# A change to a kernel

A Trainium2 kernel in raw Bass for eight cores. Each change is traced through the code before it is run; then its result is given, and at the end why.

## The inputs

From the reference program:

~~~python
D_MODEL = 2048
BATCH = 8
SEQ = 2048
DEPTH = 2
N_A_LAYERS = DEPTH // 2
N_B_LAYERS = DEPTH - N_A_LAYERS
NH_A = 8
DK_A = D_MODEL // 2 // NH_A
DV_A = D_MODEL // NH_A
QK_A = NH_A * DK_A
V_A = NH_A * DV_A
CONV_A = 4
CHUNK = 64
A_IN_COLS = 2 * QK_A + 3 * V_A + 2 * NH_A
NH_B = 16
DH_B = 128
W_B = NH_B * DH_B
QBLOCK = 128
ALPHA = (2.0 * DEPTH) ** 0.25
BETA = (8.0 * DEPTH) ** -0.25
LN_EPS = 1e-5
kernel_name = "yoco_mlstm_stickbreaking_hybrid"
def setup_inputs(seed: int = 0) -> dict:
    key = jax.random.key(seed)
    ks = jax.random.split(key, 16)
    f32 = jnp.float32
    nrm = lambda k, shape: jax.random.normal(k, shape, f32)
    x = nrm(ks[0], (BATCH, SEQ, D_MODEL))
    a_w_in = nrm(ks[1], (N_A_LAYERS, D_MODEL, A_IN_COLS)) * D_MODEL ** -0.5
    i_bias = 0.1 * nrm(ks[2], (N_A_LAYERS, NH_A))
    f_bias = jnp.linspace(3.0, 6.0, NH_A, dtype=f32)[None, :] + 0.1 * nrm(ks[3], (N_A_LAYERS, NH_A))
    a_gate_b = jnp.concatenate([i_bias, f_bias], axis=-1)
    a_conv_w = nrm(ks[4], (N_A_LAYERS, CONV_A, 2 * QK_A)) * CONV_A ** -0.5
    a_conv_b = 0.01 * nrm(ks[5], (N_A_LAYERS, 2 * QK_A))
    a_head_g = 1.0 + 0.02 * nrm(ks[6], (N_A_LAYERS, V_A))
    a_w_out = nrm(ks[7], (N_A_LAYERS, V_A, D_MODEL)) * (V_A ** -0.5) * BETA
    a_ln_g = 1.0 + 0.02 * nrm(ks[8], (N_A_LAYERS, D_MODEL))
    a_ln_b = 0.02 * nrm(ks[9], (N_A_LAYERS, D_MODEL))
    kv_w = nrm(ks[10], (D_MODEL, 2 * W_B)) * D_MODEL ** -0.5
    b_w_in = nrm(ks[11], (N_B_LAYERS, D_MODEL, 2 * W_B)) * D_MODEL ** -0.5
    b_w_out = nrm(ks[12], (N_B_LAYERS, W_B, D_MODEL)) * (W_B ** -0.5) * BETA
    b_ln_g = 1.0 + 0.02 * nrm(ks[13], (N_B_LAYERS, D_MODEL))
    b_ln_b = 0.02 * nrm(ks[14], (N_B_LAYERS, D_MODEL))
    return {"x": x, "a_w_in": a_w_in, "a_gate_b": a_gate_b, "a_conv_w": a_conv_w, "a_conv_b": a_conv_b,
            "a_head_g": a_head_g, "a_w_out": a_w_out, "a_ln_g": a_ln_g, "a_ln_b": a_ln_b,
            "kv_w": kv_w, "b_w_in": b_w_in, "b_w_out": b_w_out, "b_ln_g": b_ln_g, "b_ln_b": b_ln_b}
~~~

## The kernel

This version passes the check below. Parts that the changes do not touch are left out, as marked.

~~~python
import contextlib
import math
import numpy as np
import concourse.bass as bass
import concourse.mybir as mybir
from concourse.bass_utils import run_bass_kernel_spmd
F32 = mybir.dt.float32
BF16 = mybir.dt.bfloat16
AF = mybir.ActivationFunctionType
ALU = mybir.AluOpType
AX = mybir.AxisListType
S = 2048
D = 2048
KC = 16
NT = 16
NH_A = 8
NH_B = 16
NI = NH_A * NT
ALPHA = (2.0 * 2) ** 0.25
LN_EPS = 1e-5
SCALE = 128.0 ** -0.5
LAST = NH_B - 1
NR = 44
WV_COLS = [slice(0, 256 * KC)] + [slice(256 * KC + 2048 * q, 256 * KC + 2048 * q + 2048) for q in range(4)]
X0 = [(None, None, q) for q in range(4)]
FIRST = [(0, 0, None), X0[0]] + [(u, 0, None) for u in (1, 2, 3)] + [X0[1]] + [(u, 4, None) for u in range(4)]
FIRST += [X0[2], (0, 8, None), (1, 8, None), X0[3], (2, 8, None), (3, 8, None)]
ENGINES = ("pe", "act", "dve", "pool", "sp")
def qk_unit(b):
    if b < 16:
        return b % 4 // 2, b // 4, b % 2
    return b // 8, b % 8 // 2, b % 2
def qk_bank(b):
    return (3, 4, 6, 7)[b % 4] if b < 16 else 3 + b % 2
PROLOGUE = [(8, 2), (8, 3)]
def u_slot(b):
    h, tb, kind = qk_unit(b)
    base = 4 if h == 1 else 0
    return base + kind + 2 * (tb % 2), base + kind + 2 * ((tb + 1) % 2)
def u_before(b):
    return -1 if b < 8 else b - 8 if b < 16 else b - 8 if b < 18 else -1 if b < 20 else b - 4
def acc_slot(b):
    return b % 4 if b < 16 else b % 2
def acc_before(b):
    return b - 4 if b < 16 else b - 2
def qk_number(h, tb, kind):
    return 4 * tb + 2 * h + kind if h < 2 else 8 * h + 2 * tb + kind
OA = [(t, nb) for nb in range(4) for t in range(3)]
OA += [(t, nb) for t in range(3, NT - 2) for nb in range(4)]
OA += [(t, nb) for nb in range(4) for t in (NT - 2, NT - 1)]
OA_AT = {x: n for n, x in enumerate(OA)}
def ax_slot(t):
    return 0 if t == 0 else t + 3 if t < 4 else (t - 3) % 4
def ax_before(t):
    return max([x for x in range(t) if ax_slot(x) == ax_slot(t)] + [-1])
def ax_loads(t):
    return sum(ax_slot(x) == ax_slot(t) for x in range(t + 1))
def pj_unit(n):
    h, r = n // 16, n % 16
    if h == LAST:
        return h, (0, 1, 3, 2)[r % 4], r // 4
    return (h, r % 4, r // 4) if h == 0 else (h, r // 4, r % 4)
def pj_number(h, kind, tb):
    if h == LAST:
        return 16 * h + 4 * tb + (0, 1, 3, 2)[kind]
    return 16 * h + (4 * tb + kind if h == 0 else 4 * kind + tb)
PJ_Z = [n for n in range(16 * NH_B) if pj_unit(n)[1] == 3]
PJ_Z_AT = {n: m for m, n in enumerate(PJ_Z)}
BLOCKS = [(h, gq, j) for h in range(NH_B) for gq in range(4) for j in range(4)]
def block_size(k):
    return 4 * BLOCKS[k][1] + BLOCKS[k][2] + 1
def block_chunks(k):
    return [(max(0, b - 4), b) for b in range(block_size(k), 0, -4)]
CHUNKS = [(k, ci) for k in range(len(BLOCKS)) for ci in range(len(block_chunks(k)))]
CHUNK_AT = {x: c for c, x in enumerate(CHUNKS)}
PIECES = [(k, ci) for k in range(len(BLOCKS)) for ci in range(0, len(block_chunks(k)), 2)]
PIECE_AT = {x: p for p, x in enumerate(PIECES)}
def chunks_to(k):
    return CHUNK_AT[k, len(block_chunks(k)) - 1] + 1
def pieces_to(k):
    return PIECE_AT[k, (len(block_chunks(k)) - 1) // 2 * 2] + 1
def ring(sizes, limit):
    at, over, pos = [], [], 0
    for i, n in enumerate(sizes):
        if pos + n > limit(i):
            pos = 0
        at.append(pos)
        over.append(max([q for q in range(i) if at[q] < pos + n and pos < at[q] + sizes[q]] + [-1]))
        pos += n
    return at, over
AA_POS, AA_OVER = ring([block_size(k) for k in range(len(BLOCKS))], lambda i: 32)
G_POS, G_OVER = ring([4 * (g % 4) + 4 for g in range(4 * NH_B)], lambda g: NR if g < 56 else 28)
MG_DIRECT = (4 * NH_B - 8, 4 * NH_B - 4)
MG_FREE = max(g for g in range(4 * NH_B) if G_POS[g] + 4 * (g % 4) + 4 > 28)
OB = [(t, nb) for nb in range(4) for t in range(3)] + [(t, nb) for t in range(3, NT) for nb in range(4)]
OB_AT = {x: n for n, x in enumerate(OB)}
def timetable():
    row = {e: [] for e in ENGINES}
    def put(e, t, step, i=0):
        row[e].append((t, step, i))
    qk_end = {}
    t = 9.0
    for tb in range(4):
        if tb == 0:
            for t, u, c, c1 in ((12, 0, 0, 4), (13, 1, 0, 4), (14, 2, 0, 4), (15, 3, 0, 4), (18, 0, 4, 8), (19, 1, 4, 8),
                                (20, 2, 4, 8), (21, 3, 4, 8), (24.9, 0, 8, 12), (26.4, 1, 8, 12), (29, 0, 12, 16),
                                (30, 1, 12, 16), (31, 2, 8, 16), (33, 3, 8, 16)):
                put("pe", t, "qks", (tb, u, c, c1))
                t += 0.217 * (c1 - c)
                qk_end[u] = t
                if u == 3 and c < 8 or u == 1 and c == 12:
                    put("pe", t, "gate", (0, c - c % 8 if c == 12 else c, c1))
            continue
        w = 4 if tb == 1 else 8
        for c in range(0, KC, w):
            if tb == 3 and c == 8:
                put("pe", t, "gate", (3, 0, 16))
                t += 1.9
                t_gate = t
            for u in range(4):
                if tb == 3 and (c, u) in PROLOGUE:
                    put("pe", t, "pro", PROLOGUE.index((c, u)))
                    t += 0.4
                put("pe", t, "qks", (tb, u, c, c + w))
                t += w * 0.2165
                qk_end[4 * tb + u] = t
        if tb < 3:
            put("pe", t, "gate", (tb, 0, 16))
            t += 1.9
    put("dve", t_gate + 0.2, "pd", 0)
    put("act", t_gate + 0.6, "pa", 0)
    put("dve", t_gate + 4.1, "pd", 1)
    put("dve", t_gate + 6.2, "pd", 2)
    put("dve", t_gate + 8.6, "pd", 3)
    put("dve", t_gate + 9.0, "pd", 4)
    put("dve", t_gate + 12.4, "pd", 5)
    put("act", t_gate + 12.9, "pa", 1)
    pst, prec, pv, poz = {}, {}, {}, {}
    put("pe", t, "pro", 2)
    t += 0.4
    put("pe", t, "v", (0, 0, 16))
    t += 16 * 0.11
    pv[0] = max(t, t_gate + 13.2)
    put("pe", t, "oz", (0, 0, 8))
    t += 8 * 0.217
    put("pe", t, "pro", 3)
    t += 0.4
    put("pe", t, "oz", (1, 0, 7))
    t += 7 * 0.217
    put("pe", t, "v", (1, 0, 16))
    t = max(t, pv[0] + 0.8) + 16 * 0.11
    pv[1] = t
    put("pe", t, "oz", (0, 8, 16))
    t += 8 * 0.217
    poz[0] = t
    for i in range(1, NI):
        if i == 1:
            for x in (0, 1):
                put("pe", t, "st", x)
                t += 0.06
                pst[x] = t
            put("pe", t, "oz", (i, 7, 11))
            t += 4 * 0.217
            put("pe", t, "rec", 0)
            t += 0.33
            prec[0] = t
            put("pe", t, "oz", (i, 11, 15))
            t += 4 * 0.217
            put("pe", t, "rec", 1)
            t += 0.33
            prec[1] = t
            put("pe", t, "oz", (i, 15, 16))
            t += 0.217
            poz[1] = t
            continue
        put("pe", t, "v", (i, 0, 9))
        t += 9 * 0.11
        put("pe", t, "st", i)
        pst[i] = t + 0.1
        t += 0.06
        put("pe", t, "v", (i, 9, 16))
        t += 7 * 0.11
        pv[i] = t
        put("pe", t, "oz", (i, 0, 7))
        t += 7 * 0.217
        put("pe", t, "rec", i)
        t += 0.33
        prec[i] = t
        put("pe", t, "oz", (i, 7, 16))
        t += 9 * 0.217
        poz[i] = t
        h = i // 16 + 1
        if 2 <= h < NH_A and i % 2:
            b = 8 * h + i % 16 // 2
            put("pe", t, "qk", b)
            t += 16 * 0.217
            qk_end[b] = t
    tap, qt = {-1: 0}, {-4: 0, -3: 0, -2: 0, -1: 0}
    for b in range(8 * NH_A):
        h, tb, kind = qk_unit(b)
        e = qk_end[b]
        if tb:
            put("act", e + 0.1, "pad", b)
        elif h > 1:
            put("pool", e - 1.5, "pad", b)
        put("act", e + 0.15, "u", b)
        a = max(e + 0.7, qt[acc_before(b)] + 1.3)
        put("act", a, "acc", b)
        s = max(a + 0.85, tap[b - 1] + 2.35)
        for k in range(3):
            put("dve", s + 0.78 * k, "tap", (b, k))
        tap[b] = s
        put("act", s + 2.5, "sig", b)
        qt[b] = s + 3.2
        put("pool", qt[b], "qt", b)
        if kind:
            put("sp", qt[b] + 1.4, "kn", b)
    hb = {}
    for i in range(NI):
        put("act", pv[i] + 0.1, "vx", i)
        put("act", poz[i] + 0.1, "sg", i)
        put("dve", poz[i] + 0.8, "t1", i)
        put("pool", poz[i] + 1.3, "gg", i)
        put("dve", pst[i] + 0.1, "stm", i)
        put("dve", prec[i] + 0.2, "c32", i)
        if i % 16 < 15:
            put("act", prec[i] + 0.8, "cb", i + 1)
        s = max(poz[i] + 1.0, prec[i] + 0.3)
        put("dve", s, "rca", i)
        put("pool", s + 1.6, "pow", i)
        put("dve", max(poz[i] + 2.1, s + 1.65), "hn", i)
        hb[i] = max(poz[i] + 2.1, s + 1.65) + 0.6
        put("dve", hb[i], "hb", i)
        put("sp", hb[i] + 0.6, "ma", i)
    put("pool", 0.0, "first")
    put("pool", 0.1, "const")
    for h in range(2, NH_A):
        w = qk_end[15] + 0.2 if h == 2 else poz[16 * (h - 2)] + 4.0
        put("pool", w, "wq", 2 * h)
        put("pool", w + 0.01, "wq", 2 * h + 1)
    put("pool", qt[15] + 1.5, "wv", 1)
    for h in range(2, NH_A):
        put("pool", poz[16 * (h - 1) - 1] + 1.5, "wv", h)
    for k in range(80):
        put("pool", poz[math.ceil(6 + 1.25 * k)] + 3.0, "cast", k)
    for tb in range(4):
        put("pool", poz[16 * 7 + 4 * tb + 3] + 2.0, "awo", tb)
    t += 0.5
    done = {}
    po = {}
    behind = []
    for n, (tile, nb) in enumerate(OA):
        if n < 12 and n % 3 == 0:
            t = max(t, hb[112 + 2] + 6.0)
        put("pe", t, "oa", n)
        t += 16 * 0.2165
        po[n] = t
# ... lines 258 to 270 left out
    for tile in range(NT):
# ... lines 272 to 274 left out
        if prev < 0:
            s = qt[63] + 1.0 if tile == 0 else poz[111] + 1.0 if tile < 4 else hb[127] + 0.7
        else:
            s = done[prev] + 5.0
# ... lines 279 to 297 left out
    def z_ready():
        if c == len(CHUNKS):
            return math.inf
        k = CHUNKS[c][0]
        if AA_OVER[k] >= 0 and AA_OVER[k] not in tt_end:
            return math.inf
        h, gq, _ = BLOCKS[k]
        r = max(evd.get(pj_number(h, k, tb), math.inf) for k in (0, 1) for tb in range(gq + 1)) + 1.0
        if c == 0:
            r = max(r, done[15] + 3.0)
        return max(r, scan_end[c - 5] + 1.6 if c > 4 else 0)
    def transposes():
        nonlocal sp_free
        while held and (G_OVER[held[0] // 4] < 0 or G_OVER[held[0] // 4] in av_end):
            k = held.pop(0)
            s = max(sub_end[k] + 0.1, sp_free, av_end.get(G_OVER[k // 4], 0) + 0.1)
            put("sp", s, "tt", k)
            sp_free = s + 1.3
            tt_end[k] = s + 2.0 + 0.25 * block_size(k)
    def output_group():
        nonlocal t, ob
        put("pe", t, "ob", ob)
        t += 16 * 0.217
        s = max(t + 0.1, res_at.get(ob - 1, 0) + 1.4, xa_at() + 8.0 if ob < 12 else 0)
        put("dve", s, "resb", ob)
        late = min(1.0, max(0, clk["dve"] - s))
        clk["dve"] = max(clk["dve"], s) + 1.4
        res_at[ob], ob_end[ob] = s, s + 0.7 + late
        ob += 1
    def xa_at():
        return max(evd[pj_number(LAST, 3, 3)], av_end.get(59, 0)) + 0.5
    def av_ready():
        if g == 4 * NH_B or 4 * g + 3 not in tt_end:
            return math.inf
        h, gq = g // 4, g % 4
        r = max([tt_end[4 * g + 3]] + [vvd.get((h, tb), math.inf) for tb in range(gq + 1)])
        r = max(r, evd.get(pj_number(h, 3, gq), math.inf))
        return max(r + {59: 6.0, 60: 6.0, 62: 12.0, 63: 10.0}.get(g, 4.0), st_end.get(g - 1, 0) + 0.9)
# ... lines 336 to 412 left out
    behind = []
    for m, (tile, nb) in enumerate(OB):
        e = max(ob_end[m], res_at[m] - 0.1)
        if nb == 3:
# ... lines 417 to 450 left out
def build():
    nc = bass.Bass("TRN2", target_bir_lowering=False)
    dt_in = lambda name, shape: nc.dram_tensor(name, shape, F32, kind="ExternalInput").ap()
# ... lines 454 to 469 left out
    y_out = nc.dram_tensor("y", [S, D], F32, kind="ExternalOutput").ap()
    internal = lambda name, shape: nc.dram_tensor(name, shape, BF16, kind="Internal").ap()
# ... lines 472 to 476 left out
    with contextlib.ExitStack() as es:
        sb = lambda name, shape, dt: es.enter_context(nc.sbuf_tensor(name, shape, dt))
        sem = lambda name: es.enter_context(nc.semaphore(name))
        sems = lambda name, n: [sem(f"{name}{i}") for i in range(n)]
        REG = {"X": sb("REGX", [128, 32768], BF16), "H": sb("REGH", [128, 32768], BF16), "W": sb("REGW", [128, 39168], BF16)}
        def tile(reg, off, shape, dt):
            n = math.prod(shape) * (2 if dt is F32 else 1)
            o = int(off * 512)
            v = REG[reg][:, o:o + n]
            if dt is F32:
                v = v.bitcast(F32)
            if len(shape) == 2:
                v = v.rearrange("p (a b) -> p a b", a=shape[0])
            elif len(shape) == 3:
                v = v.rearrange("p (a b c) -> p a b c", a=shape[0], b=shape[1])
            return v
        ID32 = sb("ID32", [128, 128], F32)
        ONE32 = sb("ONE32", [128, 128], F32)
        MASKC = sb("MASKC", [128, 128], F32)
        MASKL = sb("MASKL", [128, 128], F32)
        PRT = sb("PRT", [128, 80], F32)
        SM = sb("SM", [128, 4], F32)
        BNS = sb("BNS", [128, 6, 4, 6], F32)
        BST = sb("BST", [128, 2, 6], F32)
        BMVB = sb("BMVB", [128, 4, 4], F32)
        PSA = es.enter_context(nc.psum_tensor("PSA", [128, 4096], F32))
        PS = [PSA[:, i * 512:(i + 1) * 512] for i in range(8)]
        V, G, A_, P_, SP = nc.vector, nc.gpsimd, nc.scalar, nc.tensor, nc.sync
        XT = [tile("X", 16 * i, [KC, 512], BF16) for i in range(4)]
        WQ = [tile("H", 4 * i, [KC, 128], BF16) for i in range(4)]
        WV = [tile("H", 16 + 24 * i, [KC * 768], BF16) for i in range(2)]
        WVV = [w[:, 0:256 * KC].rearrange("p (c n) -> p c n", c=KC) for w in WV]
        WVG = [w[:, 256 * KC:].rearrange("p (c n) -> p c n", c=KC) for w in WV]
# ... lines 510 to 512 left out
        KN = [tile("W", woff[i] + 8, [NT, 128], BF16) for i in range(2)]
        ACC = [tile("W", 12 + 2 * i, [512], F32) for i in range(2)]
        SIG = [tile("W", 16 + 2 * i, [512], F32) for i in range(2)]
        ACC += [tile("H", 48.5 + 2 * i, [512], F32) for i in range(2)]
        SIG += [tile("H", 52.5 + 2 * i, [512], F32) for i in range(2)]
        U = [tile("W", 20 + 2.0625 * i, [528], F32) for i in range(4)]
        U += [tile("H", 40 + 2.0625 * i, [528], F32) for i in range(4)]
        o = 40.5
        def wt(kb, shape, dt):
            nonlocal o
            o += kb
            return tile("W", o - kb, shape, dt)
        VX = [wt(0.515625, [264], BF16) for i in range(4)]
        SG = [wt(2, [512], F32) for i in range(2)]
        T1 = [wt(1, [256], F32) for i in range(2)]
        GG = [wt(1, [256], F32) for i in range(3)]
        HN = [wt(1, [256], F32) for i in range(2)]
        HB = [wt(0.5, [256], BF16) for i in range(8)]
        CB = [wt(0.515625, [264], BF16) for i in range(2)]
        C32 = wt(1.03125, [264], F32)
        STM = [wt(0.25, [128], BF16) for i in range(3)]
        HG = wt(8, [2048], F32)
        WW, FL, DB, GI, SPF, BP, AL, TMP, TRIU = [wt(0.5, [128], F32) for _ in range(9)]
        ROW = wt(2, [4, 128], F32)
        MROW = wt(0.5625, [144], F32)
        GB = wt(0.0625, [16], F32)
        WG = wt(0.5, [KC, 16], BF16)
        SST = wt(0.125, [2, 16], F32)
        assert o <= 76.5, o
        MGA = [tile("W", 4 * i, [KC, 128], BF16) for i in range(4)]
        AX_ = [tile("W", 16 + 8 * i, [2048], F32) for i in range(4)] + [tile("H", 16 + 8 * i, [2048], F32) for i in range(3)]
        LGA = [tile("W", 48, [2048], F32), tile("W", 60, [2048], F32)]
        XB = [tile("W", 68 + 4 * i, [2048], BF16) for i in range(2)]
        X1 = [tile("H", 16 * tb, [KC, 512], BF16) for tb in range(4)]
        WSA = tile("X", 0, [4, KC * 128], BF16)
        WS = [WSA[:, i, :].rearrange("p (c n) -> p c n", c=KC) for i in range(4)]
        TT = tile("X", 16, [NR, 512], BF16)
        QK = [tile("W", 32 * i, [2, S], BF16) for i in range(2)]
        QTs, KTs = [q[:, 0, :] for q in QK], [q[:, 1, :] for q in QK]
        VTZ = tile("W", 8, [2048], F32)
        VT = VTZ[:, 0:1024].bitcast(BF16)
        TZ = [VTZ[:, 1024:1536], VTZ[:, 1536:2048]]
        VVs = [tile("W", 16 + 4 * i, [NT, 128], BF16) for i in range(2)]
        SZs = [tile("W", 24 + 16 * i, [S], F32) for i in range(2)]
        AA = tile("W", 48, [2 * S], BF16)
        STT = tile("W", 56, [2, 512], BF16)
        MK = tile("W", 58, [1024], BF16)
        RR = [tile("W", 60 + 8.25 * i, [2056], F32) for i in range(2)]
        MG = [TT[:, 28:44, :], WSA.rearrange("p a b -> p (a b)").rearrange("p (c t) -> p c t", c=KC)]
        f32v = lambda v: v.rearrange("p a b -> p (a b)").bitcast(F32)
        XA = [f32v(QK[0]), SZs[0], tile("W", 12, [2048], F32), RR[0][:, 0:2048], RR[1][:, 0:2048], f32v(TT[:, 16:24, :])]
        LNG, LNB = f32v(TT[:, 0:8, :]), f32v(TT[:, 8:16, :])
        d_wg, d_prt, d_gb, d_hg, d_cast = sem("d_wg"), sem("d_prt"), sem("d_gb"), sem("d_hg"), sem("d_cast")
        d_wq0, d_wq4 = sems("d_wq0_", 4), sems("d_wq4_", 4)
        d_wq, d_wv, d_kn, d_vv = sems("d_wq", 4), sems("d_wv", 5), sems("d_kn", 4), sems("d_vv", 4)
        d_xt = [sems("d_xt0_", 4), sems("d_xt1_", 4), sems("d_xt2_", 2), sems("d_xt3_", 2)]
        d_ma, d_ag, d_ax, d_ln, d_ya, d_x1 = sems("d_ma", 8), sems("d_ag", 4), sems("d_ax", 7), sems("d_ln", 2), sems("d_ya", 4), sems("d_x1_", 4)
        d_wb, d_tt, d_md = sems("d_wb", 4), sems("d_tt", 8), sems("d_md", 4)
        d_mg, d_xa, d_xp, d_yb, d_yl = [sems("d_mg0_", 2), sems("d_mg1_", 2)], sems("d_xa", 6), sems("d_xp", 3), sems("d_yb", 6), sem("d_yl")
        p_gate, p_pro, p_qk, p_v, p_oz, p_st, p_ku, p_num = (sem(n) for n in ("p_gate", "p_pro", "p_qk", "p_v", "p_oz", "p_st", "p_ku", "p_num"))
        p_oa, p_pj, p_z, p_av, p_ob = (sem(n) for n in ("p_oa", "p_pj", "p_z", "p_av", "p_ob"))
        a_pad, a_u, a_acc, a_sig, a_pro, a_vx, a_sg, a_cb = (sem(n) for n in ("a_pad", "a_u", "a_acc", "a_sig", "a_pro", "a_vx", "a_sg", "a_cb"))
        a_xb, a_sgm, a_ev = (sem(n) for n in ("a_xb", "a_sgm", "a_ev"))
        v_one, v_tap, v_pro, v_t1, v_stm, v_c32, v_rc, v_hn, v_hb = (sem(n) for n in ("v_one", "v_tap", "v_pro", "v_t1", "v_stm", "v_c32", "v_rc", "v_hn", "v_hb"))
        v_res, v_bn, v_lst, v_ln1, v_lab, v_scan, v_sz, v_stv, v_last = (sem(n) for n in ("v_res", "v_bn", "v_lst", "v_ln1", "v_lab", "v_scan", "v_sz", "v_stv", "v_last"))
        g_one, g_pad, g_qt, g_gg, g_pow, g_lpw, g_sub = (sem(n) for n in ("g_one", "g_pad", "g_qt", "g_gg", "g_pow", "g_lpw", "g_sub"))
        def pe():
            for _, step, i in plan["pe"]:
                if step == "qks":
                    tb, u, c0, c1 = i
                    b = 4 * tb + u
                    if tb and c0 == 0:
                        P_.wait_ge(a_acc, b - 3)
                    for c in range(c0, c1):
                        if tb == 0 and c in (0, 4, 8):
                            P_.wait_ge((d_wq0, d_wq4, d_wq)[c // 4][u], 16)
                        if tb < 2 and c % 4 == 0:
                            P_.wait_ge(d_xt[tb][c // 4], 16)
                        elif c % 8 == 0:
                            P_.wait_ge(d_xt[tb][c // 8], 16)
                        m = P_.matmul(PS[qk_bank(b)], lhsT=WQ[u][:, c, :], rhs=XT[tb][:, c, :], start=(c == 0), stop=(c == KC - 1))
                    if c1 == KC:
                        m.then_inc(p_qk, 1)
                elif step == "gate":
                    tb, c0, c1 = i
                    if c0 == 0 and tb == 0:
                        P_.wait_ge(d_wg, 16)
                    n = KC // len(d_xt[tb])
                    for q in range(c0 // n, c1 // n):
                        P_.wait_ge(d_xt[tb][q], 16)
                    for t in range(4 * tb, 4 * tb + 4):
                        for c in range(c0, c1):
                            m = P_.matmul(PS[5][:, t * 16:(t + 1) * 16], lhsT=XT[tb][:, c, (t % 4) * 128:(t % 4 + 1) * 128],
                                          rhs=WG[:, c, :], start=(c == 0 and t % 4 == 0), stop=(c == KC - 1), skip_group_check=True)
                    if c1 == KC:
                        m.then_inc(p_gate, 1)
                elif step == "pro" and i == 0:
                    P_.wait_ge(g_one, 3)
                    P_.wait_ge(a_pro, 2)
                    P_.matmul(PS[5][:, 256:384], lhsT=TRIU, rhs=SPF, start=True, stop=True).then_inc(p_pro, 1)
                elif step == "pro" and i == 1:
                    P_.wait_ge(v_pro, 4)
                    P_.transpose(out=PS[5][:, 384:512], in_=AL, identity=ID32[:]).then_inc(p_pro, 1)
                elif step == "pro" and i == 2:
                    P_.wait_ge(v_pro, 5)
                    P_.matmul(PS[5][0:1, 256:384], lhsT=SM[:, 1:2], rhs=ID32[:], start=True, stop=True)
                    P_.matmul(PS[5][0:1, 384:512], lhsT=ONE32[:, 0:1], rhs=SPF, start=True, stop=True).then_inc(p_pro, 1)
                elif step == "pro":
                    P_.wait_ge(v_pro, 17)
                    for k in range(2):
                        m = P_.matmul(PS[5][:, 128 * k:128 * k + 128], lhsT=ONE32[0:1, :], rhs=ROW[0:1, 2 + k, :], start=True, stop=True)
                    m.then_inc(p_pro, 1)
                elif step == "v":
                    i, c0, c1 = i
                    h, tb, t0 = i // 16, i % 16 // 4, i % 4 * 128
                    if c0 == 0:
                        if i:
                            P_.wait_ge(a_vx, i)
                        else:
                            P_.wait_ge(v_one, 1)
                    for c in range(c0, c1):
                        if i % 16 == 0 and c == 0:
                            P_.wait_ge(d_wv[0], 16 * (h + 1))
                        m = P_.matmul(PS[0][:, 0:256], lhsT=XT[tb][:, c, t0:t0 + 128], rhs=WVV[h % 2][:, c, :],
                                      start=(c == 0), stop=(c == KC - 1))
                    if c1 == KC:
                        m.then_inc(p_v, 1)
                elif step == "oz":
                    i, c0, c1 = i
                    h, tb, t0 = i // 16, i % 16 // 4, i % 4 * 128
                    if c0 == 0 and i > 1:
                        P_.wait_ge(v_t1, i - 1)
                    for c in range(c0, c1):
                        if i % 16 == 0 and c % 4 == 0:
                            P_.wait_ge(d_wv[1 + c // 4], 16 * (h + 1))
                        m = P_.matmul(PS[1 + i % 2], lhsT=XT[tb][:, c, t0:t0 + 128], rhs=WVG[h % 2][:, c, :],
                                      start=(c == 0), stop=(c == KC - 1))
                    if c1 == KC:
                        m.then_inc(p_oz, 1)
                elif step == "qk":
                    h, tb, kind = qk_unit(i)
                    u = 2 * (h % 2) + kind
                    if tb == 0:
                        P_.wait_ge(d_wq[u], 16 * (h // 2 + 1))
                    P_.wait_ge(a_acc, i - 1)
                    for c in range(KC):
                        m = P_.matmul(PS[qk_bank(i)], lhsT=WQ[u][:, c, :], rhs=XT[tb][:, c, :], start=(c == 0), stop=(c == KC - 1))
                    m.then_inc(p_qk, 1)
                elif step == "st":
                    h, t, b = i // 16, i % 16, 5 + i % 2
                    tsl = slice(t * 128, (t + 1) * 128)
                    P_.wait_ge(g_qt, qk_number(h, t // 4, 1) + 1)
                    if i == 0:
                        P_.wait_ge(v_pro, 19)
                        P_.wait_ge(a_pro, 5)
                    elif i == 1:
                        P_.wait_ge(a_acc, 16)
                    else:
                        P_.wait_ge(v_hn, i - 1)
                    P_.matmul(PS[b][:, 384:512], lhsT=KTa[h % 2][:, tsl], rhs=QTa[h % 2][:, tsl], start=True, stop=True,
                              skip_group_check=True).then_inc(p_st, 1)
                elif step == "rec":
                    h, t, b = i // 16, i % 16, 5 + i % 2
                    vx = VX[i % 4][:, 0:257]
                    P_.wait_ge(a_vx, i + 1)
                    P_.wait_ge(d_kn[t // 4], 16 * (h + 1))
                    if i:
                        P_.wait_ge(v_c32, i)
                    P_.matmul(PS[7][:, 0:257], lhsT=KN[h % 2][:, t, :], rhs=vx, start=True, stop=True).then_inc(p_ku, 1)
                    P_.wait_ge(v_stm, i + 1)
                    m = P_.matmul(PS[b][:, 0:257], lhsT=STM[i % 3], rhs=vx, start=True, stop=(t == 0), skip_group_check=True)
                    if t:
                        P_.wait_ge(a_cb, i - h)
                        m = P_.matmul(PS[b][:, 0:257], lhsT=QTa[h % 2][:, t * 128:(t + 1) * 128], rhs=CB[i % 2][:, 0:257],
                                      start=False, stop=True, skip_group_check=True)
                    m.then_inc(p_num, 1)
                elif step == "oa":
                    t, nb = OA[i]
                    P_.wait_ge(d_ag[t % 4], 16 * (t // 4 + 1))
                    P_.wait_ge(d_xt[nb][0], 32)
                    if i > 1:
                        P_.wait_ge(v_res, i - 1)
                    else:
                        P_.wait_ge(a_acc, 64)
                    for c in range(KC):
                        m = P_.matmul(PS[3 + i % 2], lhsT=MGA[t % 4][:, c, :], rhs=XT[nb][:, c, :], start=(c == 0), stop=(c == KC - 1))
                    m.then_inc(p_oa, 1)
                elif step == "pj":
                    n, c = i
                    h, kind, tb = pj_unit(n)
                    w = (4 * h + kind) % 4
                    if c == 0:
                        if tb == 0:
                            P_.wait_ge(d_wb[w], 16 * (h + 1))
                        if h == 0 and kind == 0:
                            for t in range(4 * tb, 4 * tb + 4):
                                P_.wait_ge(d_x1[t % 4], 16 * (tb + 1))
                        if n < 2:
                            P_.wait_ge(v_hn, NI)
                            P_.wait_ge(v_c32, NI)
                        elif n - 2 in PJ_Z_AT:
                            P_.wait_ge(v_sz, PJ_Z_AT[n - 2] + 1)
                        else:
                            P_.wait_ge(a_ev, n - 1)
                    m = P_.matmul(PS[6 + n % 2], lhsT=WS[w][:, c, :], rhs=X1[tb][:, c, :], start=(c == 0), stop=(c == KC - 1))
                    if c == KC - 1:
                        m.then_inc(p_pj, 1)
                elif step == "z":
                    k, ci = CHUNKS[i]
                    h, gq, _ = BLOCKS[k]
                    n, (b0, b1) = block_size(k), block_chunks(k)[ci]
                    if ci == 0:
                        P_.wait_ge(a_ev, max(pj_number(h, x, gq) for x in (0, 1)) + 1)
                    if i < 5:
                        P_.wait_ge(v_res, 64)
                    else:
                        P_.wait_ge(v_scan, i - 4)
# ... lines 730 to 769 left out
        def act():
            pads = 0
            for _, step, i in plan["act"]:
# ... lines 773 to 827 left out
                elif step == "xb":
                    if i > 1:
                        A_.wait_ge(d_x1[(i - 2) % 4], 16 * ((i - 2) // 4 + 1))
                    if i < 2:
                        A_.wait_ge(v_hb, NI)
                    A_.copy(out=XB[i % 2], in_=AX_[ax_slot(i)])._wait_ge(v_lab, i + 1).then_inc(a_xb, 1)
                elif step == "ev":
                    h, kind, tb = pj_unit(i)
                    tsl = slice(tb * 512, (tb + 1) * 512)
                    if i == 0:
                        A_.wait_ge(p_oa, 64)
# ... lines 839 to 859 left out
                elif step == "mg":
                    g, part = i
                    c0, c1 = ((0, 14), (14, 16))[part]
                    A_.wait_ge(d_md[g], 16 * c1)
                    if g == 0:
                        A_.wait_ge(p_av, MG_FREE + 1)
                    elif g == 1:
                        A_.wait_ge(p_pj, 16 * NH_B)
                    else:
                        A_.wait_ge(p_ob, OB_AT[4 * g - 5, 3] + 1)
                    A_.dma_start(out=MG[g % 2][:, c0:c1, :], in_=midd[c0:c1, :, g * 512:(g + 1) * 512].rearrange("c p t -> p c t")).then_inc(d_mg[g % 2][part], 16)
        def dve():
            V.memset(SM[:, 0:1], -0.5).then_inc(v_one, 1)
            V.memset(PS[0][:, 256:257], 1.0).then_inc(v_one, 1)
            nm = 0
            for _, step, i in plan["dve"]:
# ... lines 876 to 1005 left out
                elif step == "mask":
                    V.wait_ge(v_hb, NI)
                    V.memset(MK[:, 0:896], 0.0).then_inc(v_one, 1)
                    V.wait_ge(g_one, 5)
# ... lines 1010 to 1051 left out
                    t, nb = OB[i]
                    bank = (6, 7)[i % 2] if i < 12 else (6, 7, 0, 1)[i % 4]
                    seg = XA[t % 6][:, nb * 512:(nb + 1) * 512]
                    if nb == 0:
                        if t < 3:
                            V.wait_ge(d_xp[t], 32)
                        else:
                            V.wait_ge(d_xa[t % 6], 16 * (t // 6 + (t % 6 > 2)))
                        if t > 5:
                            V.wait_ge(v_lst, 2 * (NT + t - 6) + 1)
                    V.scalar_tensor_tensor(out=seg, in0=seg, scalar=ALPHA, in1=PS[bank], op0=ALU.mult,
                                           op1=ALU.add)._wait_ge(p_ob, i + 1).then_inc(v_res, 1)
                    V.bn_stats(out=BNS[:, t % 6, nb, :], in_=seg)._wait_ge(v_res, 64 + i + 1).then_inc(v_bn, 1)
                elif step == "bst":
                    q = i % 4
                    V.wait_ge(v_lab, NT + i - 3)
                    V.bn_aggr(out=BMVB[:, q, 0:2], in_=BNS[:, i % 6].rearrange("p a b -> p (a b)"))._wait_ge(v_bn, 64 + OB_AT[i, 3] + 1).then_inc(v_lst, 1)
                    V.tensor_scalar(out=BMVB[:, q, 2:3], in0=BMVB[:, q, 1:2], scalar1=LN_EPS, scalar2=None,
                                    op0=ALU.add)._wait_ge(v_lst, 2 * (NT + i) + 1).then_inc(v_lst, 1)
                elif step == "bln1":
                    xa = XA[i % 6]
                    if i == 0:
                        V.wait_ge(d_ln[0], 32)
                    V.scalar_tensor_tensor(out=xa, in0=xa, scalar=BMVB[:, i % 4, 0:1], in1=LNG, op0=ALU.subtract,
                                           op1=ALU.mult)._wait_ge(v_lst, 2 * (NT + i) + 1).then_inc(v_ln1, 1)
                elif step == "bln2":
                    xa = XA[i % 6]
                    if i == 0:
                        V.wait_ge(d_ln[1], 32)
                    V.wait_ge(v_ln1, NT + i + 1)
                    V.scalar_tensor_tensor(out=xa, in0=xa, scalar=BMVB[:, i % 4, 3:4], in1=LNB, op0=ALU.mult,
                                           op1=ALU.add)._wait_ge(g_lpw, NT + i + 1).then_inc(v_lab, 1)
                elif step == "last":
                    t, seg = NT - 1, slice(i * 512, (i + 1) * 512)
                    xa = XA[t % 6][:, seg]
                    V.scalar_tensor_tensor(out=xa, in0=xa, scalar=BMVB[:, t % 4, 0:1], in1=LNG[:, seg], op0=ALU.subtract,
                                           op1=ALU.mult)._wait_ge(v_lst, 2 * (NT + t) + 1).then_inc(v_last, 1)
                    V.wait_ge(v_last, 2 * i + 1)
                    V.scalar_tensor_tensor(out=xa, in0=xa, scalar=BMVB[:, t % 4, 3:4], in1=LNB[:, seg], op0=ALU.mult,
                                           op1=ALU.add)._wait_ge(g_lpw, NT + t + 1).then_inc(v_last, 1)
        def pool():
            for _, step, i in plan["pool"]:
                if step == "first":
                    for u, c0, q in FIRST:
                        if u is None:
                            G.dma_start(out=XT[0][:, 4 * q:4 * q + 4, :], in_=x_t[0, :, 4 * q:4 * q + 4, :]).then_inc(d_xt[0][q], 16)
                        else:
                            c1 = c0 + 4 if c0 < 8 else KC
                            done = (d_wq0, d_wq4, d_wq)[c0 // 4][u]
                            G.dma_start(out=WQ[u][:, c0:c1, :].rearrange("p a b -> p (a b)"),
                                        in_=a_wqk[u // 2, u % 2, :, 128 * c0:128 * c1]).then_inc(done, 16)
                        if (u, c0) == (3, 0):
                            G.dma_start(out=WG.rearrange("p a b -> p (a b)"), in_=a_wg).then_inc(d_wg, 16)
                    G.dma_start(out=XT[1][:, 0:4, :], in_=x_t[1, :, 0:4, :]).then_inc(d_xt[1][0], 16)
                elif step == "const":
                    G.memset(ONE32[:], 1.0).then_inc(g_one, 1)
                    for u in (0, 1, 4, 5):
                        m = G.memset(U[u][:, 0:3], 0.0)
                    m.then_inc(g_one, 1)
                    G.wait_ge(g_one, 1)
                    for dst, cmp in ((TRIU, ALU.is_ge), (ID32[:], ALU.is_equal), (MASKC[:], ALU.is_ge), (MASKL[:], ALU.is_ge)):
                        m = G.affine_select(out=dst, in_=ONE32[:], pattern=[[1, 128]], compare_op=cmp, fill=0.0, base=0, channel_multiplier=-1)
                        if dst is not TRIU:
                            m.then_inc(g_one, 1)
                    for q in (1, 2, 3):
                        G.dma_start(out=XT[1][:, 4 * q:4 * q + 4, :], in_=x_t[1, :, 4 * q:4 * q + 4, :]).then_inc(d_xt[1][q], 16)
                    for tb, j in ((2, 0), (2, 1), (3, 0), (3, 1)):
                        G.dma_start(out=XT[tb][:, 8 * j:8 * j + 8, :], in_=x_t[tb, :, 8 * j:8 * j + 8, :]).then_inc(d_xt[tb][j], 16)
                    for q, cs in enumerate(WV_COLS):
                        G.dma_start(out=WV[0][:, cs], in_=a_wv[0, :, cs]).then_inc(d_wv[q], 16)
                    G.dma_start(out=HG, in_=a_head_g.partition_broadcast(128)).then_inc(d_hg, 16)
                elif step == "wq":
                    h, kind = i // 2, i % 2
                    u = 2 * (h % 2) + kind
                    G.wait_ge(p_qk, 16 if h == 2 else 8 * (h - 1))
                    G.dma_start(out=WQ[u].rearrange("p a b -> p (a b)"), in_=a_wqk[h, kind]).then_inc(d_wq[u], 16)
                elif step == "wv":
                    if i == 1:
                        G.wait_ge(v_tap, 48)
                        G.wait_ge(g_qt, 16)
                    else:
                        G.wait_ge(p_oz, 16 * (i - 1))
                    for q, cs in enumerate(WV_COLS):
                        G.wait_ge(d_wv[q], 16 * i)
                        G.dma_start(out=WV[i % 2][:, cs], in_=a_wv[i, :, cs]).then_inc(d_wv[q], 16)
                elif step == "cast":
                    if i < 64:
                        h, k = i // 4, i % 4
                        src = (kv_w, b_w_in)[k % 2][16 * (k // 2) + h]
                        G.dma_start(out=wb16[i].rearrange("p (c n) -> p c n", c=KC), in_=src).then_inc(d_cast, 16)
                    else:
                        nb, p = (i - 64) // 4, (i - 64) % 4 * 32
                        G.dma_start(out=wo16[nb, p:p + 32], in_=b_w_out[nb, p:p + 32]).then_inc(d_cast, 16)
                elif step == "awo":
                    G.wait_ge(p_oz, 16 * 7 + 4 * i + 4)
                    G.wait_ge(p_qk, 64)
                    G.dma_start(out=XT[i], in_=a_w_out[i]).then_inc(d_xt[i][0], 16)
                elif step == "pad":
                    u = u_slot(i)[0]
                    if u_before(i) >= 0:
                        G.wait_ge(v_tap, 3 * u_before(i) + 3)
                    G.memset(U[u][:, 0:3], 0.0).then_inc(g_pad, 1)
                elif step == "qt":
                    h, tb, kind = qk_unit(i)
                    if h > 1 and tb == 0:
                        G.wait_ge(p_num, 16 * (h - 1))
                        if kind:
                            for s in d_kn:
                                G.wait_ge(s, 16 * (h - 1))
                    dst = (QTa, KTa)[kind][h % 2]
                    G.tensor_tensor(out=dst[:, tb * 512:(tb + 1) * 512], in0=ACC[acc_slot(i)], in1=SIG[acc_slot(i)],
                                    op=ALU.mult)._wait_ge(a_sig, i + 1).then_inc(g_qt, 1)
                elif step == "gg":
                    if i > 2:
                        G.wait_ge(v_hn, i - 2)
                    G.tensor_tensor(out=GG[i % 3], in0=T1[i % 2], in1=SG[i % 2][:, 0:256], op=ALU.mult)._wait_ge(v_t1, i + 1).then_inc(g_gg, 1)
                elif step == "pow":
                    q = i % 2
                    G.tensor_tensor(out=SST[:, q, 3:4], in0=SST[:, q, 2:3], in1=SM[:, 0:1], op=ALU.pow)._wait_ge(v_rc, 6 * i + 6).then_inc(g_pow, 1)
                elif step == "lpw":
                    q = i % 4
                    G.tensor_tensor(out=BMVB[:, q, 3:4], in0=BMVB[:, q, 2:3], in1=SM[:, 0:1], op=ALU.pow)._wait_ge(v_lst, 2 * i + 2).then_inc(g_lpw, 1)
                elif step == "wb":
                    h = i // 4
                    if i < 4:
                        G.wait_ge(p_oa, OA_AT[15, 0] + 1)
                        if i == 0:
                            G.wait_ge(d_cast, 16 * 80)
                    else:
                        G.wait_ge(p_pj, pj_number(h - 1, i % 4, 3) + 1)
                    G.dma_start(out=WSA[:, i % 4, :], in_=wb16[i]).then_inc(d_wb[i % 4], 16)
                elif step == "sub":
                    k, ci = PIECES[i]
                    ch = block_chunks(k)
                    last = min(ci + 1, len(ch) - 1)
                    b0, b1 = ch[last][0], ch[ci][1]
                    off, pos, r = S - 128 * block_size(k), AA_POS[k], RR[k % 2]
                    lo, hi = off + b0 * 128, off + b1 * 128
                    if ci == 0 and AA_OVER[k] >= 0:
                        for q in range(max(0, AA_OVER[k] - 15), AA_OVER[k] + 1):
                            if AA_POS[q] < pos + block_size(k) and pos < AA_POS[q] + block_size(q):
                                G.wait_ge(d_tt[q % 8], 16 * (q // 8 + 1))
                    G.tensor_tensor(out=AA[:, (pos + b0) * 128:(pos + b1) * 128], in0=r[:, lo + 1:hi + 1], in1=r[:, lo:hi],
                                    op=ALU.subtract)._wait_ge(v_scan, CHUNK_AT[k, last] + 1).then_inc(g_sub, 1)
                elif step == "wo":
                    tb, q = i
                    if tb < 3:
                        G.wait_ge(p_pj, pj_number(LAST, q, tb + 1) + 1)
                    else:
                        G.wait_ge(p_pj, 16 * NH_B)
                        if q:
                            G.wait_ge(p_ob, 2 * q)
                    cs = slice(4 * q, 4 * q + 4)
                    G.dma_start(out=X1[tb][:, cs, :], in_=wo16[tb][:, cs, :]).then_inc(d_xt[tb][0], 16)
                elif step == "xa":
                    i, half = i
                    if i == 0:
                        G.wait_ge(p_z, chunks_to(16 * LAST - 1))
                    elif i == 1:
                        G.wait_ge(v_stv, 4 * LAST)
                    else:
                        G.wait_ge(v_sz, 4 * NH_B)
                        G.wait_ge(p_av, 4 * LAST)
                    G.wait_ge(d_ya[i], 16)
                    cs = slice(1024 * half, 1024 * half + 1024)
                    G.dma_start(out=XA[i][:, cs], in_=y_out[i * 128:(i + 1) * 128, cs]).then_inc(d_xp[i], 16)
                elif step == "bpw":
                    q = i % 4
                    G.tensor_tensor(out=BMVB[:, q, 3:4], in0=BMVB[:, q, 2:3], in1=SM[:, 0:1], op=ALU.pow)._wait_ge(v_lst, 2 * (NT + i) + 2).then_inc(g_lpw, 1)
        def sp():
            SP.dma_start(out=PRT[:], in_=a_conv).then_inc(d_prt, 16)
            SP.dma_start(out=GB, in_=a_gate_b.partition_broadcast(128)).then_inc(d_gb, 16)
            for _, step, i in plan["sp"]:
# ... lines 1225 to 1242 left out
                elif step == "ax":
# ... lines 1244 to 1251 left out
                    else:
                        SP.wait_ge(v_hb, NI)
                    SP.dma_start(out=AX_[b], in_=x_in[i * 128:(i + 1) * 128, :]).then_inc(d_ax[b], 16)
                elif step == "lga":
                    for s, m in enumerate(d_ma):
                        SP.wait_ge(m, 16 * 16)
                    for k, src in enumerate((a_ln_g, a_ln_b)):
                        SP.dma_start(out=LGA[k], in_=src.partition_broadcast(128)).then_inc(d_ln[k], 16)
                elif step == "ya":
# ... lines 1261 to 1330 left out
A_KEYS = ["a_w_in", "a_gate_b", "a_conv_w", "a_conv_b", "a_head_g", "a_w_out", "a_ln_g", "a_ln_b"]
B_KEYS = ["kv_w", "b_w_in", "b_w_out", "b_ln_g", "b_ln_b"]
def _units(a, n):
    return np.ascontiguousarray(a.reshape(KC, 128, a.shape[1] // n, n).transpose(2, 1, 0, 3))
# ... lines 1335 to 1348 left out
def kernel(**inputs):
    x = np.asarray(inputs["x"], dtype=np.float32)
    w = _prep(inputs)
    nc = build()
    in_maps = [dict(w, x=np.ascontiguousarray(x[i]),
                    x_t=np.ascontiguousarray(x[i].T.reshape(KC, 128, 4, 512).transpose(2, 1, 0, 3))) for i in range(8)]
    res = run_bass_kernel_spmd(nc, in_maps, core_ids=list(range(8)))
    return np.stack([r["y"] for r in res.results], axis=0)
~~~

## The check

Each version is built for the chip and then run in the instruction-level simulator with its race detector on. The run must end, and the outputs must be finite and agree with the reference within bounds. A version can fail by a data race, a semaphore race, a deadlock, NaN or inf, wrong values, a read of memory that it has not written, or a refusal by the build. The simulator fills memory that was never written with NaN and refuses most reads of bytes that still belong to an earlier tile.

## Change 1, to the kernel above

~~~diff
--- before.py
+++ after.py
@@ -145,34 +145,25 @@
     t += 8 * 0.217
     put("pe", t, "pro", 3)
     t += 0.4
-    put("pe", t, "oz", (1, 0, 7))
-    t += 7 * 0.217
+    put("pe", t, "oz", (1, 0, 8))
+    t += 8 * 0.217
     put("pe", t, "v", (1, 0, 16))
     t = max(t, pv[0] + 0.8) + 16 * 0.11
     pv[1] = t
-    put("pe", t, "oz", (0, 8, 16))
-    t += 8 * 0.217
-    poz[0] = t
-    for i in range(1, NI):
-        if i == 1:
-            for x in (0, 1):
-                put("pe", t, "st", x)
-                t += 0.06
-                pst[x] = t
-            put("pe", t, "oz", (i, 7, 11))
-            t += 4 * 0.217
-            put("pe", t, "rec", 0)
+    for x in (0, 1):
+        put("pe", t, "st", x)
+        t += 0.06
+        pst[x] = t
+    for x, c in ((0, 8), (1, 8), (0, 12), (1, 12)):
+        put("pe", t, "oz", (x, c, c + 4))
+        t += 4 * 0.217
+        if c == 12:
+            poz[x] = t
+        if x:
+            put("pe", t, "rec", c // 4 - 2)
             t += 0.33
-            prec[0] = t
-            put("pe", t, "oz", (i, 11, 15))
-            t += 4 * 0.217
-            put("pe", t, "rec", 1)
-            t += 0.33
-            prec[1] = t
-            put("pe", t, "oz", (i, 15, 16))
-            t += 0.217
-            poz[1] = t
-            continue
+            prec[c // 4 - 2] = t
+    for i in range(2, NI):
         put("pe", t, "v", (i, 0, 9))
         t += 9 * 0.11
         put("pe", t, "st", i)
@@ -643,8 +634,10 @@
                     if c0 == 0 and i > 1:
                         P_.wait_ge(v_t1, i - 1)
                     for c in range(c0, c1):
-                        if i % 16 == 0 and c % 4 == 0:
-                            P_.wait_ge(d_wv[1 + c // 4], 16 * (h + 1))
+                        if i == 0 and c % 4 == 0:
+                            P_.wait_ge(d_wv[1 + c // 4], 16)
+                        elif i % 16 == 0 and c == 0:
+                            P_.wait_ge(d_wv[4], 16 * (h + 1))
                         m = P_.matmul(PS[1 + i % 2], lhsT=XT[tb][:, c, t0:t0 + 128], rhs=WVG[h % 2][:, c, :],
                                       start=(c == 0), stop=(c == KC - 1))
                     if c1 == KC:
@@ -1131,7 +1124,7 @@
                         G.wait_ge(g_qt, 16)
                     else:
                         G.wait_ge(p_oz, 16 * (i - 1))
-                    for q, cs in enumerate(WV_COLS):
+                    for q, cs in ((0, slice(0, 256 * KC)), (4, slice(256 * KC, 768 * KC))):
                         G.wait_ge(d_wv[q], 16 * i)
                         G.dma_start(out=WV[i % 2][:, cs], in_=a_wv[i, :, cs]).then_inc(d_wv[q], 16)
                 elif step == "cast":
~~~

### Trace

**Step 1. The diff, hunk by hunk.**
- Hunk 1 (timetable, tiles 0 and 1): `oz (1,0,7)` becomes `(1,0,8)`. `st` 0 and 1 move ahead of the second half of oz 0. The rest of oz 0 and 1 is interleaved by fours, with `rec` 0 and 1 after (1,8) and (1,12), and the `i == 1` branch goes. It touches banks 1, 2, 5, 6, 7, p_oz, p_st, p_ku, p_num, and the times `pst`, `prec`, `poz` that place other engines' steps.
- Hunk 2 (`oz` waits): tile 0 still waits d_wv[1..4]. Later heads wait only d_wv[4] at c = 0.
- Hunk 3 (`wv` loads): two DMAs per head, on d_wv[0] and d_wv[4], instead of five.

**Step 2. Are the merged weight loads fully waited for?** The second slice is 4096 to 12288, which is 16 chunks of 512, the whole of WVG. WV holds KC*768 = 12288 elements, so nothing overruns. For head 1, Pool waits d_wv[4] >= 16 and its DMA raises it to 32; the PE at i = 16 waits 16*(1+1) = 32. For head 7 the values are 112 before and 128 after, against a wait of 128. d_wv[0] is unchanged. d_wv[1..3] stop at 16, and no printed wait asks more of them. The counts agree.

**Step 3. Is the old data in WV[0] safe when head 2 is loaded?** Pool no longer waits d_wv[1..3]. Load 2 waits `G.wait_ge(p_oz, 16 * (i - 1))`, which is 16. The PE waited d_wv[1], [2], [3], [4] at c = 0, 4, 8, 12 of tile 0 before p_oz rose, so those DMAs had landed. The Trainium skill's DMA page says the full 16 means that the data has landed. The order holds through the PE. For load 1 into WV[1], `v_tap, 48` and `g_qt, 16` are unchanged.

**Step 4. Does interleaved oz read WVG early?** The order is (0,0..8), (1,0..8), (0,8..12), (1,8..12), (0,12..16), (1,12..16). Each tile 1 part follows the tile 0 part that waited for the same chunks. Accumulation is in banks 1 and 2 separately, so one group's start flag does not clear the other's bits. Each tile covers c = 0 to 15 once, and p_oz rises for 0 and then 1. This closes.

**Step 5. Are the earlier `st` and `rec` safe in PSUM?** st 0 waits g_qt, v_pro 19 and a_pro 5 before writing PS[5][384:512]. st 1 waits a_acc 16, so banks 6 and 7 are free of the last accumulators. rec 0 writes bank 7 after that wait, and writes bank 5 only after `v_stm, i + 1`. These orders are kept.

**Step 6. Times on the PE, for the cross-engine order.** The qk phase for tb = 0 ends at 34.736. tb = 1 ends at 48.592, or 50.492 with its gate. tb = 2 ends at 64.348, or 66.248 with its gate. tb = 3 reaches t_gate = 75.076 and ends at 82.804. pro 2 runs to 83.204, and v 0 to 84.964 with pv[0] = 88.276. oz (0,0,8) runs to 86.700, pro 3 to 87.100, oz (1,0,8) to 88.836, and v 1 to max(88.836, 89.076) + 1.76 = 90.836.
Then st 0 and 1 run to 90.956, oz (0,8) to 91.824, oz (1,8) to 92.692, rec 0 to prec[0] = 93.022, oz (0,12) to poz[0] = 93.890, oz (1,12) to poz[1] = 94.758, and rec 1 to 95.088.

**Step 7. Does st 1 wait on an `acc` behind `sg` 0 on ACT?** p_oz 1 now comes after st 1, which waits a_acc 16. acc 15 is placed at max(82.804 + 0.7, qt[11] + 1.3 = 72.252) = 83.504, and sg 0 at 93.990. acc 15 is ahead, so there is no cycle. cb 1 (93.822) is ahead of sg 0 on ACT, and c32 0 (93.222) is ahead of t1 0 (94.690) on DVE, so that pair agrees too.

**Step 8. Pool order.** gg 0 is at 95.190, gg 1 at 96.058 and pow 0 at 96.490. gg 1 needs t1 1, which is on DVE at 95.558. pow 0 needs rca 0, at s = max(93.890 + 1.0, 93.022 + 0.3) = 94.890. Both are ahead of hn 0, so Pool can proceed.

**Step 9. Does tile 2 begin too soon on DVE?** The loop now starts at i = 2 with t = 95.088. `v (2,0,9)` ends at 96.078, where `st` 2 is put. `pst[2] = t + 0.1` gives 96.178, and `put("dve", pst[i] + 0.1, "stm", i)` places stm 2 at 96.278.
hn 0 is placed at `max(poz[i] + 2.1, s + 1.65)` = max(95.990, 96.540) = 96.540.
So stm 2 precedes hn 0 in the DVE row. The gap does not depend on the prologue: from poz[0], stm 2 comes at 0.868 + 0.33 + 0.99 + 0.2 = 2.388, and hn 0 at 2.65.

**Step 10. What does each side wait for?** For st 2, i is neither 0 nor 1, so the PE executes `P_.wait_ge(v_hn, i - 1)`, which is v_hn >= 1. hn is the step that v_hn counts, one per tile: the projections wait `v_hn, NI`, and gg 3 waits v_hn 1 to reuse GG[0]. So v_hn reaches 1 at hn 0. stm 2 consumes the scores that st 2 puts into bank 5 and fills the STM that rec 2 reads. Its body is left out, but it must wait for p_st 3, since reading bank 5 before would be unordered.
The sort of the rows is also left out. The plan is a timed list per engine, emitted in row order, and DVE rows are put in by tap, prologue and tile families with interleaving times, so time must set the order.
The cycle is: the PE stops at st 2 for hn 0; DVE stops at stm 2 for st 2; hn 0 is behind stm 2 in the DVE queue. The Trainium skill's PSUM page calls the VectorE queue strict FIFO, so hn 0 cannot overtake.

**Step 11. Was this absent before?** In the old table poz[0] = 92.572 and prec[0] = 93.890, so rca 0 was at 94.190 and hn 0 at 95.840. Tile 1 ended at 95.305, so stm 2 was at 95.305 + 0.99 + 0.2 = 96.495, after hn 0. The change delays hn 0 by 0.700 and advances stm 2 by 0.217, which inverts them. For later tiles st i waits for hn i - 2, a whole tile earlier, so only tile 2 is caught.

**Step 12. Weighing.** The weight loads, PSUM sharing, and the ACT and Pool orders close. The inversion of stm 2 and hn 0 comes from fixed timetable arithmetic, not from run timing, and it stalls PE and DVE early in head 0, before any output is written. The remaining doubt is the left-out sort and stm body. The forecast is a deadlock.

Verdict before the run: it deadlocks (chance of passing: 5 in 100).

### Result

The version deadlocked.

~~~text
DeadlockException: Deadlock detected!
simulate(): machine quiescent with 9 timeline(s) still parked — deadlock:
  Core 0: PE waits for DVE, DVE waits for PE.
  Core 0: PE is stuck at I-753 (EventSemaphore, just before kernel.py:665): v_hn (Sem238) is 0 and must be >= 1. DVE I-19301 (TensorScalarPtr, kernel.py:958) would add 1, but comes 2 instructions after I-19299, where DVE is stuck; 127 more instructions would add to it.
  Core 0: DVE is stuck at I-19299 (TensorTensor, kernel.py:927): p_st (Sem212) is 2 and must be >= 3. PE I-754 (Matmult, kernel.py:665) would add 1, but comes 1 instruction after I-753, where PE is stuck; 125 more instructions would add to it.
  Core 0: PL is stuck at I-24107 (TensorTensor, kernel.py:1160): v_t1 (Sem234) is 2 and must be >= 3. DVE I-19313 (TensorTensor, kernel.py:920) would add 1, but comes 14 instructions after I-19299, where DVE is stuck; 125 more instructions would add to it.
  Core 0: ACT is stuck at I-16859 (Activation, kernel.py:806): p_v (Sem210) is 2 and must be >= 3. PE I-761 (Matmult, kernel.py:627) would add 1, but comes 8 instructions after I-753, where PE is stuck; 125 more instructions would add to it.
  Core 0: SP is stuck at I-27154 (EventSemaphore, just before kernel.py:1228): v_hb (Sem239) is 0 and must be >= 1. DVE I-19304 (TensorScalarPtr, kernel.py:967) would add 1, but comes 5 instructions after
~~~

## Trying a fix

Steps 9 and 10 found this: PE I-753 is the wait of st 2 for v_hn 1, DVE I-19299 is stm 2 wanting p_st 3, and I-19301 is hn 0, two instructions behind. The stm time needs a floor after hb[i - 2].

~~~diff
--- before.py
+++ after.py
@@ -213,5 +213,5 @@
         put("dve", poz[i] + 0.8, "t1", i)
         put("pool", poz[i] + 1.3, "gg", i)
-        put("dve", pst[i] + 0.1, "stm", i)
+        put("dve", max(pst[i] + 0.1, hb.get(i - 2, 0) + 0.05), "stm", i)
         put("dve", prec[i] + 0.2, "c32", i)
         if i % 16 < 15:
~~~

For tile 2, hb[0] is 97.140, so stm 2 moves to 97.190, behind hn 0 and hb 0 and ahead of hn 1 at 97.408 and c32 2 at 98.957. Later tiles keep their times, as a whole tile separates the pair. No semaphore count or buffer changes. The remaining risk is the left-out bodies: t1 1 and rca 1 now precede hn 0, though DVE had already passed them when it stopped. Chance of passing: 88 in 100.

The patched version passed the check.

The run confirms that the floor after `hb[i - 2]` removes the cycle and that no second fault follows; it was not run on a chip. The patch cures the fault: stm 2 now follows hn 0 in the DVE row. It gives up stm 2's place ahead of hn 0 and hb 0, and no part of the change. Ending oz 0 earlier among the interleaved parts would also bring hn 0 forward. No hunk was tested alone.

## Why change 1 failed

The rule is that of step 10: the VectorE queue is strict FIFO, by the Trainium skill's PSUM page, so a step must not stand ahead of one that its own producer waits for. Before the change only the timetable protected these lines: hn 0 at 95.840 against stm 2 at 96.495, a margin of 0.655.

A chip would be harmed too (not run): the emitted order is the same there, and hn 0 could not pass stm 2.

The trace in hindsight. The forecast was right. Steps 9 and 10 decided it, and they hold: stm 2 at 96.278 against hn 0 at 96.540, with `P_.wait_ge(v_hn, i - 1)` closing the cycle.

The recount agrees on poz[0] = 93.890, on the old 95.840 and 96.495, and on the shifts 0.700 and 0.217.

Step 10 rested on the left-out sort and stm body; the message bears out both, with the DVE waiting for p_st and hn 0 behind it. For steps 2 to 5, the patched version keeps the merged loads, the early st and the interleaved oz and rec, and passes.

To carry over. When a change moves steps in a timetable that fixes each engine's queue order, recompute the times of the moved steps and of every step on any engine whose time is derived from them, and check that no step waits, directly or through another engine, on a step that stands behind it in the same in-order queue.
